# A change to a kernel

A Trainium2 kernel in raw Bass. Each change is traced through the code before it is run; then its result is given, and at the end why.

## The inputs

From the reference program:

~~~python
D_MODEL = 1024
BATCH = 1
SEQ = 256
DEPTH = 2
GRID_W = 64
CTX_LEN = 256
N_EVEN = (DEPTH + 1) // 2
N_ODD = DEPTH // 2
MLSTM_HEADS = 4
MLSTM_DQK = 64
MLSTM_DV = 128
MLSTM_CHUNK = 64
HGRN_HEADS = 4
HGRN_DK = 128
HGRN_DV = 128
HGRN_CHUNK = 32
HYENA_WIDTH = 512
HYENA_GROUPS = 8
HYENA_ORDER = 2
HYENA_EMB = 33
HYENA_FILTER_HIDDEN = 64
HYENA_SHORT = 3
HYENA_TARGET = 1e-2
HYENA_FAST_PCT = 0.3
HYENA_SLOW_PCT = 1.5
RET_HEADS = 4
RET_DQK = 128
RET_DV = 128
RET_CHUNK = 64
ROPE_BASE = 10000.0
N_EXPERTS = 64
TOP_K = 8
EXPERT_HIDDEN = 256
SHARED_HIDDEN = 256
ROUTED_SCALE = 2.5
MOE_BLOCK = 128
DEEPNORM_ALPHA = (2 * DEPTH) ** 0.25
DEEPNORM_BETA = (8 * DEPTH) ** -0.25
EPS = 1e-5
NEG_BIG = -1e30
MLSTM_SPLITS = (MLSTM_HEADS * MLSTM_DQK, MLSTM_HEADS * MLSTM_DQK, MLSTM_HEADS * MLSTM_DV, MLSTM_HEADS * MLSTM_DV, 4 * MLSTM_HEADS)
HGRN_SPLITS = (HGRN_HEADS * HGRN_DK, HGRN_HEADS * HGRN_DV, HGRN_HEADS * HGRN_DK, HGRN_HEADS * HGRN_DK, HGRN_HEADS * HGRN_DV)
~~~

The reference program's inputs, by name, type and shape:

~~~text
x: float32 [1, 256, 1024]
c: float32 [1, 1024]
ctx: float32 [1, 256, 1024]
c_ctx: float32 [1024]
ada_w: float32 [2, 1024, 6144]
ada_b: float32 [2, 6144]
ln_w: float32 [2, 2, 1024]
ln_b: float32 [2, 2, 1024]
even_w_in: float32 [1, 1024, 4112]
mlstm_gate_b: float32 [1, 4, 4]
mlstm_norm_w: float32 [1, 512]
hgrn_lb: float32 [1, 512]
hgrn_norm_w: float32 [1, 512]
even_w_out: float32 [1, 1024, 1024]
odd_w_in: float32 [1, 1024, 3584]
hy_conv_w: float32 [1, 3, 1536]
hy_conv_b: float32 [1, 1536]
hy_f_w1: float32 [1, 33, 64]
hy_f_b1: float32 [1, 64]
hy_f_w2: float32 [1, 64, 64]
hy_f_b2: float32 [1, 64]
hy_f_w3: float32 [1, 64, 64]
hy_f_b3: float32 [1, 64]
hy_f_freq: float32 [1, 64]
hy_f_wout: float32 [1, 64, 2048]
hy_skip: float32 [1, 2, 512]
hy_norm_w: float32 [1, 512]
ret_log_decay: float32 [1, 2, 4]
ret_norm_w: float32 [1, 512]
odd_w_out: float32 [1, 1024, 1024]
router_w: float32 [2, 1024, 64]
router_bias: float32 [2, 64]
exp_w1: float32 [2, 64, 1024, 256]
exp_w3: float32 [2, 64, 1024, 256]
exp_w2: float32 [2, 64, 256, 1024]
sh_w1: float32 [2, 1024, 256]
sh_w3: float32 [2, 1024, 256]
sh_w2: float32 [2, 256, 1024]
~~~

## The kernel

This version passes the check below. Parts that the changes do not touch are left out, as marked.

~~~python
import itertools
import math
from contextlib import ExitStack
from dataclasses import dataclass
import numpy as np
import concourse.bass as bass
from concourse import mybir
P = 128
D = 1024
KT = D // P
T = 512
NT = T // P
CTX = 256
LAT = 256
TW = 512
HEADS = 4
# ... lines 17 to 20 left out
TOPK = 8
# ... lines 22 to 28 left out
DEPTH = 4
# ... lines 30 to 37 left out
HYW = 512
# ... lines 39 to 52 left out
def shape_tables():
    i = np.arange(P)
    ident = np.eye(P, dtype=np.float32)
# ... lines 56 to 60 left out
    slots, half = np.arange(P)[:, None], SB // 2
# ... lines 62 to 111 left out
def new_sem(g, name):
    g.n_sems += 1
    sem = g.nc.alloc_semaphore(f"{name}_{g.n_sems}")
    g.sems.append(sem)
    return sem
# ... lines 117 to 156 left out
class Prefetch:
    def __init__(self, g, take, ctx, name, shape, source):
        self.tile = take(ctx, shape)
        self.loaded, self.source = new_sem(g, f"{name}_loaded"), source
    def start(self, eng):
        eng.dma_start(self.tile[:], self.source).then_inc(self.loaded, 16)
class AdaRows:
    PER_GROUP = 4
    def __init__(self, g, work, slots, bank, rows):
        self.g, self.slots, self.bank, self.rows = g, slots, bank, rows
        self.work = work
        self.pieces = [(i, l, group, part) for i, (l, group) in enumerate(work) for part in range(self.PER_GROUP)]
        self.loaded = [new_sem(g, "ada_w_loaded") for _ in slots]
        self.used, self.copied, self.turned, self.added = (new_sem(g, x) for x in ("ada_w_used", "ada_rows_copied", "ada_turned", "ada_added"))
# ... lines 171 to 183 left out
        bank = self.g.bank[self.bank]
# ... lines 185 to 192 left out
    def copy(self, act, i):
        act.wait_ge(self.used, self.PER_GROUP * (i + 1))
        if i >= len(self.rows):
            act.wait_ge(self.turned, i - len(self.rows) + 1)
        for j in range(4):
            self.g.nc.scalar.activation(self.rows[i % len(self.rows)][32 * j:32 * j + 2], self.g.bank[self.bank][32 * j:32 * j + 2, :],
                                        ACT.Copy).then_inc(self.copied, 1)
    def turn(self, pe, i):
# ... lines 201 to 203 left out
        last.then_inc(self.turned, 1)
    def add(self, dve, i):
        nc, (l, group) = self.g.nc, self.work[i]
        part = slice(group * 16, group * 16 + 16)
        dve.wait_ge(self.turned, i + 1)
        src = self.g.bank[self.bank][:].rearrange("p (c j x) -> p j c x", c=4, x=32)[:, :, :, 0:2]
        nc.vector.tensor_tensor(self.g.mods[:, l, part].rearrange("p (j c) v -> p j c v", j=4), src,
                                self.g.ada_bias[:, l, part].rearrange("p (j c) -> p j c", j=4).unsqueeze(3).broadcast_to([P, 4, 4, 2]), ALU.add).then_inc(self.added, 1)
        dve.wait_ge(self.added, 2 * i + 1)
        scale = {0: 1, 1: 3, 2: 4}[group]
# ... lines 214 to 216 left out
def start_stage(g):
    nc = g.nc
    c_loaded, table_loaded, bias_loaded, h_loaded, act_done, zeroed = (new_sem(g, x) for x in (
        "c_loaded", "tables_loaded", "ada_b_loaded", "h_loaded", "silu_done", "zero_row_ready"))
    with ExitStack() as ctx:
        ring = g.arena.bottom(ctx, [P, 4, 2 * 2048])
        ada = AdaRows(g, [(0, 0)], [ring[:, i] for i in range(4)], 0, [g.ada_rows[:, 0]])
        with nc.Block() as block:
            @block.sync
            def _(sp):
                sp.dma_start(g.c_cols[:], g.dram["c_cols"]).then_inc(c_loaded, 16)
                ada.load(sp)
                sp.dma_start(g.base[:], g.dram["t_base"]).then_inc(table_loaded, 16)
                sp.dma_start(g.ada_bias[:], g.dram["ada_b"].rearrange("l p c -> p l c")).then_inc(bias_loaded, 16)
                sp.dma_start(g.h[:], g.dram["x_all"]).then_inc(h_loaded, 16)
                sp.wait_ge(h_loaded, 16)
            @block.gpsimd
            def _(pool):
                pool.memset(g.zero_row[:], 0.0).then_inc(zeroed, 1)
                pool.memset(g.ada_rows[:], 0.0).then_inc(zeroed, 1)
                pool.wait_ge(zeroed, 2)
            @block.scalar
            def _(act):
                act.wait_ge(c_loaded, 16)
                nc.scalar.activation(g.c_act[:], g.c_cols[:], ACT.Silu).then_inc(act_done, 1)
                act.wait_ge(zeroed, 2)
                ada.copy(act, 0)
            @block.tensor
            def _(pe):
                pe.wait_ge(act_done, 1)
                for n in range(len(ada.pieces)):
                    ada.multiply(pe, n)
                pe.wait_ge(table_loaded, 16)
                ada.turn(pe, 0)
            @block.vector
# ... lines 252 to 264 stand in the diff
        last = g.nc.tensor.matmul(bank[:, j * P:(j + 1) * P], col, g.ident, start=True, stop=True)
# ... lines 266 to 277 stand in the diff
            prefetch.start(sp)
# ... lines 279 to 308 stand in the diff
        self.ring = g.arena.bottom(ctx, [P, self.SLOTS, KT, 512])
        self.loaded = [new_sem(g, "w_in_loaded") for _ in range(self.SLOTS)]
        self.next = 0
    def load(self, eng):
        slot = self.next % self.SLOTS
        eng.dma_start(self.ring[:, slot], self.weights[self.groups[self.next]]).then_inc(self.loaded[slot], 16)
        self.next += 1
    def start(self, eng):
        for _ in self.groups[:self.SLOTS]:
            self.load(eng)
def projection_stage(g, weights, jobs, side=None, prefetched=None):
    nc = g.nc
    produced, squashed, act_evac, dve_evac = (new_sem(g, x) for x in ("proj_produced", "proj_sigmoid", "proj_act_evac", "proj_dve_evac"))
    outs = []
    for gi, (_, kind, tiles, dst, fn) in enumerate(jobs):
        for j in (range(4) if kind == "T" else range(len(tiles))):
# ... lines 325 to 332 left out
    with ExitStack() as ctx:
        w_in = prefetched or InputWeights(g, ctx, weights, [w for w, *_ in jobs])
# ... lines 335 to 341 left out
        with nc.Block() as block:
            @block.sync
            def _(sp):
                for gi in range(w_in.next, len(jobs)):
                    if gi >= SLOTS:
                        sp.wait_ge(produced, last_of[gi - SLOTS] + 1)
                    w_in.load(sp)
                if side:
                    side.sync(sp)
            if side:
                @block.gpsimd
                def _(pool):
                    side.load(pool)
            @block.tensor
            def _(pe):
                for n in range(slots):
# ... lines 358 to 361 left out
                    gi, kind, tiles, j, dst, fn = outs[n]
# ... lines 363 to 382 left out
            def _(act):
                for n in range(slots):
# ... lines 385 to 388 left out
                    gi, kind, tiles, j, dst, fn = outs[n]
                    wd = (tiles[-1] + 1 - tiles[0]) * P if kind == "T" else 512
# ... lines 391 to 401 left out
            def _(dve):
                for n in range(slots):
# ... lines 404 to 407 left out
                    gi, kind, tiles, j, dst, fn = outs[n]
                    wd = (tiles[-1] + 1 - tiles[0]) * P if kind == "T" else 512
# ... lines 410 to 432 left out
class EvenSide:
# ... lines 434 to 439 left out
    def __init__(self, g, ctx, s, room, ring):
# ... lines 441 to 446 left out
        self.loaded, self.made, self.activated, self.step, self.turned, self.act_step, self.moved = (new_sem(g, x) for x in (
# ... lines 448 to 453 left out
        self.side_loaded, self.scored, self.rows_made, self.clamped, self.exped, self.weighted, self.read, self.summed = (new_sem(g, x) for x in (
            "mlstm_w_loaded", "scores_ready", "max_rows_ready", "clamped", "exp_ready", "weights_ready", "values_used", "values_summed"))
        self.mstep, self.var_ready, self.rooted, self.normed, self.mix_turned, self.mix_copied = (new_sem(g, x) for x in (
# ... lines 457 to 460 left out
        self.through = lambda h, d: self.first(h, d) + per[d]
        half = {(d, jj): sum(1 for j, *_ in self.pieces[d] if j // 2 == jj) for d in range(2) for jj in range(2)}
        order = [(0, 0), (1, 0), (0, 1), (1, 1)]
        self.weighed = lambda h, d, jj: h * sum(per) + sum(half[x] for x in order[:order.index((d, jj)) + 1])
        self.link = self.mlink = self.plink = None
# ... lines 466 to 648 left out
        link = self.link = self.link or Chain(dve, self.step)
# ... lines 650 to 701 left out
        link = self.plink = self.plink or Chain(dve, self.pstep)
# ... lines 703 to 776 left out
        link, tri = self.mlink, self.g.lower if d else self.g.upper
# ... lines 778 to 787 left out
        nc, link, g = self.g.nc, self.mlink, self.g
# ... lines 789 to 791 left out
        for half in range(2):
# ... lines 793 to 809 left out
        nc, link, st, y = self.g.nc, self.mlink, self.st, self.y[:]
# ... lines 811 to 817 left out
        nc, link, st, y = self.g.nc, self.mlink, self.st, self.y[:]
# ... lines 819 to 825 left out
def norm_stage(g, y, tiles, groups, center, gate, w_name, mix_base, tag, prefetch=None, rows=()):
    nc = g.nc
    nt = len(tiles)
    width = 512 // groups
    loaded, step, rooted, turned, copied, row_ready, row_copied = (new_sem(g, x) for x in (
        "norm_w_loaded", "norm_step", "norm_root", "mix_turned", "mix_copied", "row_ready", "row_copied"))
    with ExitStack() as ctx:
# ... lines 833 to 836 left out
        with nc.Block() as block:
            @block.sync
            def _(sp):
                sp.dma_start(w[:], g.dram[w_name]).then_inc(loaded, 16)
                if prefetch:
                    prefetch.start(sp)
# ... lines 843 to 862 left out
            def _(act):
                def keep_rows(some):
                    for n in some:
                        act.wait_ge(row_ready, n + 1)
                        nc.scalar.activation(rows[n][-1], g.bank[4 + n % 4][:], ACT.Copy).then_inc(row_copied, 1)
                keep_rows(range(min(4, len(rows))))
                act.wait_ge(step, marks["var"])
                nc.scalar.activation(st[:, 1], st[:, 1], ACT.Sqrt).then_inc(rooted, 1)
                keep_rows(range(4, len(rows)))
                for c in range(4):
                    act.wait_ge(turned, c + 1)
                    nc.scalar.activation(g.mix[:, mix_base + c, tiles[0] * P:(tiles[-1] + 1) * P],
                                         g.bank[c][:, 0:nt * P], ACT.Copy).then_inc(copied, 1)
            @block.tensor
            def _(pe):
                for n, (layer, which, v, half, _) in enumerate(rows):
                    if n >= 4:
                        pe.wait_ge(row_copied, n - 3)
                    mod_row_half(g, layer, which, v, half, g.bank[4 + n % 4]).then_inc(row_ready, 1)
                pe.wait_ge(step, marks["gated"])
                for c in range(4):
                    for n in range(nt):
                        last = nc.tensor.transpose(g.bank[c][:, n * P:(n + 1) * P], y[:, n, c * P:(c + 1) * P], g.ident)
                    last.then_inc(turned, 1)
def hgrn_stage(g, s, prefetch):
# ... lines 888 to 892 left out
    (zeroed, turned, k1_ready, scored, masked, located, stated, state_zeroed, out_ready, added) = (new_sem(g, x) for x in (
        "sc_zeroed", "k1_turned", "k1_ready", "hgrn_scored", "hgrn_masked", "s_loc_ready", "state_ready", "state_zeroed",
        "hgrn_out_ready", "hgrn_added"))
    with ExitStack() as ctx:
# ... lines 897 to 903 left out
        with nc.Block() as block:
            @block.gpsimd
            def _(pool):
                pool.memset(sc, 0.0).then_inc(zeroed, 1)
                pool.wait_ge(zeroed, 1)
            @block.sync
            def _(sp):
                prefetch.start(sp)
            @block.tensor
            def _(pe):
                def turn_keys(n):
# ... lines 915 to 921 left out
                    last.then_inc(turned, 1)
# ... lines 923 to 958 left out
            def _(act):
                for n in range(len(seq)):
                    act.wait_ge(turned, n + 1)
                    if n >= 2:
                        act.wait_ge(located, HEADS * TILE_CH * (n - 1))
                    nc.scalar.activation(k1t[n % 2], g.bank[0][:].rearrange("p (h t) -> p h t", h=HEADS), ACT.Copy).then_inc(k1_ready, 1)
# ... lines 965 to 1001 left out
class Norm:
    y: object
    groups: int
    center: bool
    gate: object
    w_name: str
    rows: list
def tail_stage(g, l, tiles, norm, w_out, z, ln, vt, shift, scale):
    nc = g.nc
    nt = len(tiles)
    streams = range(2) if tiles[0] == 0 else range(1)
    v_rows = g.v_dram[l].rearrange("(n p) d -> n p d", p=P)
    (ln_loaded, router_loaded, produced, used, step, rooted, shifted, stored, turned, copied, scored, squashed, row_made, row_copied) = (
        new_sem(g, x) for x in ("ln_loaded", "router_loaded", "y_produced", "y_used", "ln_step", "ln_root", "v_ready", "v_stored", "v_turned",
                                "v_copied", "router_scored", "router_sigmoid", "row_made", "row_copied"))
    gate_rows = row_halves(l, 5, streams, g.mod_row)
# ... lines 1018 to 1024 stand in the diff
        stats, mv, rw = sb("ln_stats", [P, 2, 2, 6]), sb("ln_mv", [P, 4, 4]), sb("router_w", [P, KT, EXPERTS])
        sq, st, nw = (g.arena.bottom(ctx, shape) for shape in ([P, nt, 512], [P, 2, nt, groups], [P, 512]))
        marks = {}
        w = w_out.tile
        with nc.Block() as block:
            @block.sync
            def _(sp):
                sp.dma_start(nw, g.dram[norm.w_name]).then_inc(norm_loaded, 16)
                sp.dma_start(rw[:], g.dram["router_w"][l]).then_inc(router_loaded, 16)
                sp.wait_ge(mix_turned, nt)
                sp.dma_start(ln, g.dram["ln_rows"][l, 0]).then_inc(ln_loaded, 16)
                load_experts(g, sp, l, 0, LOADED_IN_TAIL[l])
                for n in range(nt):
                    sp.wait_ge(shifted, n + 1)
                    sp.dma_start(v_rows[n], vt[:, n]).then_inc(stored, 16)
                sp.wait_ge(stored, 16 * nt)
            @block.vector
            def _(dve):
                link = Chain(dve, step)
                if norm.center:
                    link(nc.vector.tensor_reduce(st[:, 0], flat, AX.X, ALU.add))
                    link(nc.vector.tensor_scalar(st[:, 0], st[:, 0], 1.0 / width, None, ALU.mult))
                    link(nc.vector.tensor_tensor(flat, flat, st[:, 0].unsqueeze(3).broadcast_to([P, nt, groups, width]), ALU.subtract))
                link(nc.vector.tensor_tensor(sq[:], y, y, ALU.mult))
                link(nc.vector.tensor_reduce(st[:, 1], sq.rearrange("p i (n w) -> p i n w", w=width), AX.X, ALU.add))
                link(nc.vector.tensor_scalar(st[:, 1], st[:, 1], 1.0 / width, EPS, ALU.mult, ALU.add))
                marks["norm"] = link.n
                dve.wait_ge(norm_rooted, 1)
                link(nc.vector.reciprocal(st[:, 1], st[:, 1]))
                for n in range(nt):
                    link(nc.vector.tensor_tensor(flat[:, n], flat[:, n], st[:, 1, n].unsqueeze(2).broadcast_to([P, groups, width]), ALU.mult))
                    if n == 0:
                        dve.wait_ge(norm_loaded, 16)
# ... lines 1058 to 1064 stand in the diff
                    for half in range(2):
                        cols = slice(half * 512, (half + 1) * 512)
                        dve.wait_ge(produced, 2 * n + half + 1)
                        nc.vector.tensor_tensor(zz[:, cols], g.bank[(2 * n + half) % 4][:], g.mod_row[:, v, cols], ALU.mult).then_inc(used, 1)
                    dve.wait_ge(used, 2 * n + 2)
                    link(nc.vector.scalar_tensor_tensor(zz, g.h[:, i], ALPHA, zz, ALU.mult, ALU.add))
                    for half in range(2):
                        link(nc.vector.bn_stats(stats[:, n % 2, half], zz[:, half * 512:(half + 1) * 512]))
# ... lines 1073 to 1077 left out
                    link(nc.vector.tensor_scalar(zz, zz, mv[:, n, 0:1], mv[:, n, 2:3], ALU.subtract, ALU.mult))
                    if n == 0:
# ... lines 1080 to 1085 stand in the diff
            def _(pe):
                def output(n, half):
                    u, i = 2 * n + half, tiles[n]
# ... lines 1089 to 1102 left out
                def turn(n):
                    pe.wait_ge(shifted, n + 1)
                    for half in range(2):
                        if n:
                            pe.wait_ge(copied, 2 * (n - 1) + half + 1)
                        for j in range(4):
                            k = 4 * half + j
                            last = nc.tensor.transpose(g.bank[4 + half][:, j * P:(j + 1) * P], vt[:, n, k * P:(k + 1) * P], g.ident)
                        last.then_inc(turned, 1)
                def score(n):
                    i = tiles[n]
                    pe.wait_ge(copied, 2 * n + 2)
# ... lines 1115 to 1132 stand in the diff
                    if n + 1 < nt:
                        output(n + 1, 0)
# ... lines 1135 to 1141 left out
                for n, (layer, which, v, half, _) in enumerate(gate_rows):
                    mod_row_half(g, layer, which, v, half, g.bank[n]).then_inc(row_made, 1)
            @block.scalar
            def _(act):
# ... lines 1146 to 1160 stand in the diff
                    for half in range(2):
                        act.wait_ge(turned, 2 * n + half + 1)
                        nc.scalar.activation(g.xt[:, 4 * half:4 * half + 4, i * P:(i + 1) * P],
                                             g.bank[4 + half][:].rearrange("p (k t) -> p k t", k=4), ACT.Copy).then_inc(copied, 1)
                    act.wait_ge(scored, n + 1)
                    nc.scalar.activation(g.sig[:, n], g.bank[6 + n % 2][:, 0:EXPERTS], ACT.Sigmoid).then_inc(squashed, 1)
# ... lines 1167 to 1173 stand in the diff
        "ln_loaded", "ln_step", "ln_root", "ln_normed", "diag_made", "y_rows_used", "y_rows_added"))
    BY_PE = 5
    BY_DVE = TOPK - BY_PE
    PAIRS = TOPK // 2
    RING = 13
    fetched = [new_sem(g, f"y_fetched{s}") for s in range(RING)]
    rows = y_dram.rearrange("(n p j k) d -> n j p k d", p=P, j=PAIRS, k=2)
# ... lines 1181 to 1184 left out
    sh_down, sh_down_loaded = rest[:, 0:2 * D], new_sem(g, "sh_down_loaded")
    ln, z = (rest[:, (2 + 2 * i) * D:(4 + 2 * i) * D].rearrange("p (a d) -> p a d", a=2) for i in range(2))
    with ExitStack() as ctx:
# ... lines 1188 to 1193 stand in the diff
        with nc.Block() as block:
            @block.sync
            def _(sp):
                load_expert(sp, sh_down, g.dram["experts"][l * (EXPERTS + 1), W13 // PIECE:]).then_inc(sh_down_loaded, 16)
                for u in range(nt * PAIRS):
                    if u >= RING:
                        n, j = (u - RING) // PAIRS, (u - RING) % PAIRS
                        by_pe = min(2 * j + 2, BY_PE)
                        sp.wait_ge(rows_used, n * BY_PE + by_pe)
                        if 2 * j + 2 > BY_PE:
                            sp.wait_ge(rows_added, n * BY_DVE + 2 * j + 2 - BY_PE)
# ... lines 1205 to 1210 stand in the diff
                for n in range(nt):
                    for m in range(2):
                        for half in range(2):
                            nc.tensor.matmul(g.bank[2 * n + half][:], r["sh_hidden"][m][:, n * P:(n + 1) * P],
                                             sh_down[:, m * D + half * 512:m * D + (half + 1) * 512], start=m == 0, stop=False)
                    for k in range(BY_PE):
                        at, count = piece(n, k)
                        pe.wait_ge(fetched[at], count)
                        pe.wait_ge(diag_made, n * BY_PE + k + 1)
                        for half in range(2):
                            last = nc.tensor.matmul(g.bank[2 * n + half][:], diag[:, n * BY_PE + k], ring[:, at, k % 2, half * 512:(half + 1) * 512],
                                                    start=False, stop=k == BY_PE - 1)
                        last.then_inc(rows_used, 1)
            @block.vector
            def _(dve):
                link = Chain(dve, step)
                def gather_up(n):
                    i, zz = tiles[n], z[:, n % 2]
                    v = 1 if i < 2 else 0
                    for k in range(BY_PE, TOPK):
# ... lines 1231 to 1233 left out
                        if k == BY_PE:
                            nc.vector.tensor_scalar(zz, row, gate, None, ALU.mult).then_inc(rows_added, 1)
                        else:
                            nc.vector.scalar_tensor_tensor(zz, row, gate, zz, ALU.mult, ALU.add).then_inc(rows_added, 1)
# ... lines 1238 to 1249 left out
                def scale(n):
# ... lines 1251 to 1253 left out
                    marks["scale", n] = link.n
                def finish(n):
                    zz = z[:, n % 2]
                    dve.wait_ge(normed, n + 1)
# ... lines 1258 to 1264 stand in the diff
                        finish(n - 1)
                    scale(n)
                finish(nt - 1)
            @block.scalar
            def _(act):
                for n in range(nt):
                    for k in range(BY_PE):
                        nc.scalar.activation(diag[:, n * BY_PE + k], g.ident, ACT.Copy, scale=r["gate"][:, n, k:k + 1]).then_inc(diag_made, 1)
                for n in range(nt):
                    act.wait_ge(step, marks["var", n])
                    nc.scalar.activation(mv[:, n, 3:4], mv[:, n, 2:3], ACT.Sqrt).then_inc(rooted, 1)
                    act.wait_ge(step, marks["scale", n])
                    nc.scalar.activation(z[:, n % 2], z[:, n % 2], ACT.Identity, bias=mv[:, n, 3:4], scale=mv[:, n, 2:3]).then_inc(normed, 1)
# ... lines 1278 to 1286 left out
def routing_stage(g, l, tiles, r):
    nc = g.nc
    nt = len(tiles)
    NB = r["max_blocks"]
    (loaded, step, ranked, marked, indexed, listed, laid, weighed) = (new_sem(g, x) for x in (
        "router_loaded", "router_step", "ranks_ready", "slots_marked",
        "slots_indexed", "slot_list_copied", "slots_laid_out", "scores_picked"))
    sh_loaded, sh_up_ready, sh_silu_ready = (new_sem(g, x) for x in ("shared_loaded", "sh_up_ready", "sh_silu_ready"))
# ... lines 1295 to 1324 left out
            def _(sp):
                sp.dma_start(rb, g.dram["router_b"][l]).then_inc(loaded, 16)
                load_expert(sp, shared[:, 0:W13], experts[0, 0:W13 // PIECE]).then_inc(sh_loaded, 16)
                load_experts(g, sp, l, LOADED_IN_TAIL[l], LOADED_IN_ROUTING[l])
# ... lines 1329 to 1421 left out
            def _(act):
                act.wait_ge(sh_up_ready, 1)
                nc.scalar.activation(silu, g.bank[0][:, 0:n_tok], ACT.Silu).then_inc(sh_silu_ready, 1)
                act.wait_ge(indexed, nt)
                nc.scalar.activation(listing, g.bank[4][0:SB, 0:NB], ACT.Copy).then_inc(listed, 1)
            @block.gpsimd
            def _(pool):
                for n in range(nt):
                    pool.wait_ge(step, marks["slot", n])
                    pool.tensor_tensor(in_slot[:, n % 2], in_slot[:, n % 2], val[:, n].unsqueeze(2).broadcast_to([P, TOPK, SB]), ALU.mult).then_inc(marked, 1)
                for n in range(nt):
                    pool.wait_ge(step, marks["picked"])
                    pool.tensor_tensor(onehot[:, n], onehot[:, n], sig[:, n].unsqueeze(1).broadcast_to([P, TOPK, EXPERTS]), ALU.mult).then_inc(weighed, 1)
def blocks_stage(g, l, n_tok, r, v_dram, y_dram):
# ... lines 1436 to 1438 left out
    gathered, stored = ([new_sem(g, f"{x}{q}") for q in range(DEPTH)] for x in ("gathered", "stored"))
# ... lines 1440 to 1446 left out
    with ExitStack() as ctx:
# ... lines 1448 to 1459 left out
        with nc.Block() as block:
            @block.sync
            def _(sp):
                def load(turn, s):
                    e = turn * SLOTS + s
                    end = sp.value_load(r["ends"][0:1, bass.ds(e - SLOTS, 1)], min_val=0, max_val=r["max_blocks"])
                    sp.wait_ge(y_done, end)
                    sp.sem_inc(loads_sent, 1)
                    load_expert(sp, w[:, s], experts[e]).then_inc(loaded[s], 16)
                load_experts(g, sp, l, LOADED_IN_ROUTING[l], SLOTS - 1)
                sp.wait_ge(sh_up_done, 1)
                load_experts(g, sp, l, SLOTS - 1, SLOTS)
                with sp.Fori(1, WHOLE_TURNS) as turn:
                    for s in range(SLOTS):
                        load(turn, s)
                for s in range(LAST_EXPERTS):
                    load(WHOLE_TURNS, s)
            @block.gpsimd
            def _(pool):
# ... lines 1479 to 1486 left out
                def list_scatter(b, p, q, again=True):
                    if again:
                        pool.wait_ge(stored[q], 16 * p)
                        pool.sem_inc(stores_sent, 1)
                    pool.tensor_copy(sidx[q][:], r["scatter"][:, bass.ds(b, 1)]).then_inc(scatter_listed, 1)
                def scatter(b, q):
# ... lines 1493 to 1495 left out
                    pool.indirect_dma_start(y_halves, bass.IndirectOffsetOnAxis(ap=sidx[q][:], axis=0), y[:, q], None,
                                            bounds_check=2 * TOPK * n_tok - 1, oob_is_err=False).then_inc(stored[q], 16)
                def turned(b):
# ... lines 1499 to 1530 left out
                for q in range(DEPTH):
                    pool.wait_ge(stored[q], 16 * turns)
                    pool.sem_inc(all_stored, 1)
            @block.tensor
            def _(pe):
                def turn_hidden(b):
                    pe.wait_ge(hidden_done, b + 1)
                    nc.tensor.transpose(g.bank[2][:, 0:P], hidden, g.ident).then_inc(hid_turned, 1)
# ... lines 1539 to 1585 left out
            def _(act):
                def squash(b):
                    act.wait_ge(up_done, b + 1)
                    act.wait_ge(hidden_done, b)
                    nc.scalar.activation(silu, g.bank[1][:, 0:P], ACT.Silu).then_inc(silu_done, 1)
                act.wait_ge(sh_up_done, 1)
                nc.scalar.activation(sh_silu, g.bank[SHARED_BANK][:, 0:n_tok], ACT.Silu).then_inc(sh_silu_done, 1)
                turns = all_turns(act)
                act.wait_ge(up_done, 1)
                nc.scalar.activation(silu, g.bank[1][:, 0:P], ACT.Silu).then_inc(silu_done, 1)
                for q in range(1, DEPTH):
                    squash(q)
                with act.Fori(1, turns) as p:
                    for q in range(DEPTH):
                        squash(DEPTH * p + q)
            @block.vector
            def _(dve):
# ... lines 1603 to 1613 left out
                def copy_y(b, p, q, again=True):
                    dve.wait_ge(y_done, b + 1)
                    if again:
                        dve.wait_ge(stored[q], 16 * p)
# ... lines 1618 to 1642 left out
                        turn(p, q)
                for q in range(DEPTH):
# ... lines 1645 to 1651 stand in the diff
    max_blocks = most_blocks(n_tok)
    v_dram, y_dram = g.v_dram[l], g.y_dram[0:TOPK * n_tok]
    with ExitStack() as ctx:
        sb = lambda n, shape, dt=F32: ctx.enter_context(nc.sbuf_tensor(f"moe_{n}{l}", shape, dt))
        r = {"max_blocks": max_blocks, "gate": sb("gate", [P, nt, TOPK]), "gather": sb("gather", [P, max_blocks, 2], U32)[:],
             "scatter": sb("scatter", [P, max_blocks], U32)[:], "sh_hidden": (sb("sh_hidden", [P, n_tok])[:], g.xt[:].rearrange("p k t -> p (k t)")[:, KT * T - n_tok:]),
             "turns": sb("turns", [1, 1], mybir.dt.int32), "befores": sb("befores", [1, EXPERTS], mybir.dt.int32), "lasts": sb("lasts", [1, EXPERTS], mybir.dt.int32),
             "ends": sb("ends", [1, EXPERTS], mybir.dt.int32), "w": g.w,
# ... lines 1660 to 1666 stand in the diff
    with ExitStack() as ctx:
        g.mix = g.arena.top(ctx, [P, KT, T])
# ... lines 1669 to 1673 left out
        with ExitStack() as c3:
# ... lines 1675 to 1683 left out
            s["prep"] = [{"k": late[:, 1, 0], "K1": flat(ff), "D1": late[:, 1, 1], "Q1": flat(qkT), "Q2": flat(e[:, 0]), "dend": dend[:, 0]},
                         {"k": flat(g.mod_row), "K1": flat(fb), "D1": flat(e[:, 1]), "Q1": v1.rearrange("p i h c -> p (i h c)")[:, 0:2048], "Q2": flat(o),
                          "dend": dend[:, 1]}]
            ones = new_sem(g, "v_ones")
            with ExitStack() as c4:
                with nc.Block() as block:
                    @block.gpsimd
                    def _(pool):
# ... lines 1692 to 1698 stand in the diff
                projection_stage(g, g.dram["even_w_in"], [
                    (0, "T", allt, lambda j: (qT if j < 2 else kT)[:, j % 2], "q_scale"),
                    (1, "N", allt, lambda j: v1[:, j, :, 0:P], "heads"),
                    (2, "N", allt, lambda j: o[:, j], "sigmoid"),
                    (3, "T", allt, lambda j: q[:, j], "silu"),
                    (5, "T", allt, lambda j: ff[:, j], "sigmoid"),
                    (6, "T", allt, lambda j: fb[:, j], "sigmoid"),
                    (4, "N", allt, lambda j: v[:, j], "copy"),
                    (7, "N", allt, lambda j: hg[:, j], "silu")],
                    lambda ctx: EvenSide(g, ctx, s, room, [late[:, i].rearrange("p a c -> p (a c)") for i in range(2)]), prefetched=w_in)
# ... lines 1709 to 1711 left out
        shift, scale, z = (x.rearrange("p (v d) -> p v d", v=2) for x in (late[:, 1, 1], flat(v), flat(q)))
        norm = Norm(y, HEADS, False, hg, "hgrn_norm_w",
# ... lines 1714 to 1717 left out
class HyenaShifts:
    def __init__(self, g, ctx, u):
        self.g, self.u = g, u
        self.rows = g.nc.dram_tensor("hy_padded", (3, LAT + 2, HYW), F32, kind="Internal").ap()
        last = g.arena.bottom(ctx, [P, 2 * HYW])
# ... lines 1723 to 1727 left out
        self.cleared = new_sem(g, "hy_ends_cleared")
        self.kept = [new_sem(g, "hy_stream_kept") for _ in range(3)]
        self.shifted = [new_sem(g, "hy_shifted") for _ in range(3)]
    def clear_ends(self, eng):
        for row in (0, LAT + 1):
            eng.dma_start(self.rows[:, row], self.g.zero_row[:]).then_inc(self.cleared, 16)
    def move(self, eng, turn, stream):
        rows = self.rows[stream]
        eng.dma_start(rows[1:LAT + 1].rearrange("(i p) c -> p i c", p=P), self.u[:, :, stream]).then_inc(self.kept[stream], 16)
        if turn == 0:
            eng.wait_ge(self.cleared, 32)
        eng.wait_ge(self.kept[stream], 16)
        eng.dma_start(self.prev[stream], rows[0:LAT].rearrange("(i p) c -> p i c", p=P)).then_inc(self.shifted[stream], 16)
        eng.dma_start(self.nxt[stream], rows[2:LAT + 2].rearrange("(i p) c -> p i c", p=P)).then_inc(self.shifted[stream], 16)
class HyenaFilters:
# ... lines 1743 to 1751 left out
    def __init__(self, g, ctx, filt, then, shifts):
# ... lines 1753 to 1758 left out
        self.loaded, self.made, self.stepped, self.sines, self.decayed = (new_sem(g, x) for x in (
# ... lines 1760 to 1762 left out
        self.link = None
# ... lines 1764 to 1769 left out
        for prefetch in self.then:
# ... lines 1771 to 1806 left out
        link = self.link = self.link or Chain(dve, self.stepped)
# ... lines 1808 to 1829 left out
def hyena_stage(g, u, filt, tables, shifts):
    nc = g.nc
    step = new_sem(g, "hy_step")
    uspec, kspec, kcopied, pointed, inv = (new_sem(g, x) for x in (
        "u_spectrum", "k_spectrum", "k_copied", "spec_ready", "conv_ready"))
    with ExitStack() as ctx:
        sb = lambda n, shape: g.arena.bottom(ctx, shape)
        prev, nxt, shifted = shifts.prev, shifts.nxt, shifts.shifted
# ... lines 1838 to 1845 left out
        with nc.Block() as block:
            @block.vector
            def _(dve):
                link = Chain(dve, step)
                def convolve(stream):
                    part = slice(stream * HYW, (stream + 1) * HYW)
                    dve.wait_ge(shifted[stream], 32)
# ... lines 1853 to 1912 left out
            def _(act):
                for order in range(2):
                    for c in range(2):
                        for f in range(2):
                            act.wait_ge(kspec, 4 * order + 2 * c + f + 1)
                            nc.scalar.activation(ker[:, order, c, f], g.bank[4 * order + 2 * c + f][:], ACT.Copy).then_inc(kcopied, 1)
class RetentionSide:
    BANKS, TAIL = 8, 0
    def __init__(self, g, work, decays, q, k):
# ... lines 1922 to 1927 left out
        self.rope_loaded = new_sem(g, "rope_loaded")
# ... lines 1929 to 1931 left out
        self.loaded, self.exped, self.stepped = (new_sem(g, x) for x in ("ret_loaded", "ret_exp", "ret_step"))
        self.link = None
# ... lines 1934 to 1946 left out
    def act(self, act, h):
# ... lines 1948 to 1953 left out
        for d, dst in enumerate((self.decays[:, h], self.back[:, h % 2])):
            self.g.nc.scalar.activation(dst, self.delta[:, d], ACT.Exp, scale=self.lg[:, d, h:h + 1]).then_inc(self.exped, 1)
    def rotate(self, dve, src, i, output):
        nc, link = self.g.nc, self.link
# ... lines 1958 to 1975 left out
        nc, link = self.g.nc, self.link or Chain(dve, self.stepped)
        self.link = link
# ... lines 1978 to 1984 left out
def retention_stage(g, q, k, v, y, e, prefetch):
    nc = g.nc
    turned, copied, scored, weighted, summed, ycopied = (new_sem(g, x) for x in (
        "qk_turned", "qk_copied", "ret_scored", "ret_weighted", "ret_summed", "ret_copied"))
    with ExitStack() as ctx:
        sb = lambda n, shape: g.arena.bottom(ctx, shape)
        qT, kT = sb("qT", [P, HEADS, LAT]), sb("kT", [P, HEADS, T])
        with nc.Block() as block:
            @block.sync
            def _(sp):
                prefetch.start(sp)
# ... lines 1996 to 2008 left out
            def _(pe):
                for h in range(HEADS):
# ... lines 2011 to 2015 left out
                    last.then_inc(turned, 1)
# ... lines 2017 to 2019 left out
                    last.then_inc(turned, 1)
# ... lines 2021 to 2031 left out
            def _(act):
                for h in range(HEADS):
                    act.wait_ge(turned, 2 * h + 1)
                    nc.scalar.activation(qT[:, h], g.bank[2 * (h % 2)][:, 0:LAT], ACT.Copy, scale=float(P) ** -0.5).then_inc(copied, 1)
                    act.wait_ge(turned, 2 * h + 2)
                    nc.scalar.activation(kT[:, h], g.bank[2 * (h % 2) + 1][:], ACT.Copy).then_inc(copied, 1)
            @block.vector
            def _(dve):
                for h in range(HEADS):
                    for j in range(NT):
                        dve.wait_ge(scored, h * NT + j // 2 * 2 + 2)
                        nc.vector.tensor_tensor(e[:, h, j], e[:, h, j], g.bank[2 * (h % 2) + j // 2][:, (j % 2) * LAT:(j % 2 + 1) * LAT], ALU.mult).then_inc(weighted, 1)
                    if h >= 1:
                        finish(dve, h - 1)
                finish(dve, HEADS - 1)
def odd_layer(g):
    nc = g.nc
    allt, lat = list(range(NT)), [2, 3]
    with ExitStack() as ctx:
        g.mix = g.arena.top(ctx, [P, KT, T])
        with ExitStack() as c2:
            sb = lambda n, shape: g.arena.bottom(c2, shape)
            u, filt = sb("hy_u", [P, 2, 3, HYW]), sb("hy_filt", [P, 2, 2, 2, HYW])
            tables = {name: Prefetch(g, g.arena.bottom, c2, f"hy_{name}", shape, g.dram[source]) for name, shape, source in (
                ("conv", [P, 4, 3 * HYW], "hy_conv"), ("dft", [P, 8 * LAT], "t_dft"), ("skip", [P, 2, HYW], "hy_skip"))}
# ... lines 2057 to 2063 stand in the diff
            hyena_stage(g, u[:], filt, tables, shifts)
            norm_stage(g, u[:, :, 2], lat, HYW // GROUP, False, None, "hy_norm_w", 0, "y")
        w_out = Prefetch(g, g.arena.top, ctx, "w_out1", [P, KT, D], g.dram["odd_w_out"])
        pair = g.arena.top(ctx, [P, 2, 2, 512])
        rg, y = pair[:, 0], pair[:, 1]
        with ExitStack() as c2:
# ... lines 2070 to 2072 left out
            projection_stage(g, g.dram["odd_w_in"], [
                (3, "N", lat, lambda j: q[:, j], "copy"),
                (4, "N", allt, lambda j: k[:, j], "copy"),
                (5, "N", allt, lambda j: v[:, j], "copy"),
# ... lines 2077 to 2083 stand in the diff
    g.nc, g.dram, g.n_sems, g.sems = nc, dram, 0, []
    with ExitStack() as ctx:
        sb = lambda n, shape: ctx.enter_context(nc.sbuf_tensor(n, shape, F32))
        g.h = sb("h", [P, NT, D])
        g.xt = sb("xt", [P, KT, T])
# ... lines 2089 to 2091 left out
        g.mods = sb("mods", [P, 2, MODS * KT, 2])
        g.mod_row = sb("mod_row", [P, 2, D])
        g.ident, g.upper, g.lower = (g.base[:, i * P:(i + 1) * P] for i in range(3))
# ... lines 2095 to 2101 left out
        g.bank = [ctx.enter_context(nc.psum_tensor(f"bank{i}", [P, 512], F32)) for i in range(8)]
        g.y_dram = nc.dram_tensor("y_rows", (T * TOPK, D), F32, kind="Internal").ap()
        g.v_dram = [nc.dram_tensor(f"v_tokens{l}", (n, D), F32, kind="Internal").ap() for l, n in enumerate((T, LAT))]
# ... lines 2105 to 2113 left out
        recycle_sems(g)
        moe(g, 0, list(range(NT)))
# ... lines 2116 to 2128 stand in the diff
    i = {k: np.asarray(v) for k, v in i.items()}
    L = 2
# ... lines 2131 to 2136 left out
    ln = np.stack([i["ln_w"], i["ln_b"]], 2)
    a["ln_rows"] = np.broadcast_to(ln[:, :, None], (L, 2, P, 2, D))
    we = i["even_w_in"][0]
    groups, gates = np.concatenate([we[:, :1536], we[:, 1552:]], 1), we[:, 1536:1552]
# ... lines 2141 to 2179 left out
~~~

## The check

Each version is built for the chip and then run in the instruction-level simulator with its race detector on. The run must end, and the outputs must be finite and agree with the reference within bounds. A version can fail by a data race, a semaphore race, a deadlock, NaN or inf, wrong values, a read of memory that it has not written, or a refusal by the build. The simulator fills memory that was never written with NaN and refuses most reads of bytes that still belong to an earlier tile.

## Change 1, to the kernel above

~~~diff
--- before.py
+++ after.py
@@ -252,13 +252,6 @@
             def _(dve):
                 dve.wait_ge(bias_loaded, 16)
                 ada.add(dve, 0)
-def mod_rows(g, l, which):
-    for v in range(2):
-        for k in range(KT):
-            col = g.mods[:, l, which * KT + k, v:v + 1].broadcast_to([P, P])
-            last = g.nc.tensor.matmul(g.bank[4 + 2 * v + k // 4][:, (k % 4) * P:(k % 4 + 1) * P], col, g.ident,
-                                      start=True, stop=True)
-    return last
 def mod_row_half(g, l, which, v, half, bank):
     for j in range(4):
         col = g.mods[:, l, which * KT + 4 * half + j, v:v + 1].broadcast_to([P, P])
@@ -266,12 +259,11 @@
     return last
 def row_halves(l, which, streams, tile):
     return [(l, which, v, half, tile[:, v, half * 512:(half + 1) * 512]) for v in streams for half in range(2)]
-def modulate_stage(g, l, shift, scale, tiles, rows, prefetch):
+def modulate_stage(g, l, shift, scale, prefetch):
     nc = g.nc
-    t0, n = tiles[0] * P, len(tiles) * P
-    streams = [(1, 0, CTX), (0, CTX, T)] if tiles[0] == 0 else [(0, CTX, T)]
-    turned, modulated, row_ready, row_copied = (new_sem(g, x) for x in ("turned", "modulated", "row_ready", "row_copied"))
+    turned, by_act, by_dve = (new_sem(g, x) for x in ("turned", "modulated_by_act", "modulated_by_dve"))
     mods = g.mods[:, l]
+    streams = ((1, 0, CTX), (0, CTX, T))
     with nc.Block() as block:
         @block.sync
         def _(sp):
@@ -279,30 +271,23 @@
         @block.tensor
         def _(pe):
             for k in range(KT):
-                if k >= 4:
-                    pe.wait_ge(modulated, len(streams) * (k - 3))
-                for i in tiles:
-                    last = nc.tensor.transpose(g.bank[k % 4][:, i * P:(i + 1) * P], g.h[:, i, k * P:(k + 1) * P], g.ident)
+                for i in range(NT):
+                    last = nc.tensor.transpose(g.bank[k][:, i * P:(i + 1) * P], g.h[:, i, k * P:(k + 1) * P], g.ident)
                 last.then_inc(turned, 1)
-            if rows is not None:
-                mod_rows(g, l, rows).then_inc(row_ready, 1)
         @block.scalar
         def _(act):
-            for k in range(KT):
+            for k in range(0, KT, 2):
                 act.wait_ge(turned, k + 1)
                 for v, a, b in streams:
-                    nc.scalar.activation(g.xt[:, k, a:b], g.bank[k % 4][:, a:b], ACT.Identity,
-                                         bias=mods[:, shift * KT + k, v:v + 1],
-                                         scale=mods[:, scale * KT + k, v:v + 1]).then_inc(modulated, 1)
+                    nc.scalar.activation(g.xt[:, k, a:b], g.bank[k][:, a:b], ACT.Identity, bias=mods[:, shift * KT + k, v:v + 1],
+                                         scale=mods[:, scale * KT + k, v:v + 1]).then_inc(by_act, 1)
         @block.vector
         def _(dve):
-            if rows is None:
-                return
-            dve.wait_ge(row_ready, 1)
-            for v in range(2):
-                for half in range(2):
-                    nc.vector.tensor_copy(g.mod_row[:, v, half * 512:(half + 1) * 512],
-                                          g.bank[4 + 2 * v + half][:]).then_inc(row_copied, 1)
+            for k in range(1, KT, 2):
+                dve.wait_ge(turned, k + 1)
+                for v, a, b in streams:
+                    nc.vector.tensor_scalar(g.xt[:, k, a:b], g.bank[k][:, a:b], mods[:, scale * KT + k, v:v + 1],
+                                            mods[:, shift * KT + k, v:v + 1], ALU.mult, ALU.add).then_inc(by_dve, 1)
 class InputWeights:
     def __init__(self, g, ctx, weights, groups, slots=3):
         self.weights, self.groups, self.SLOTS = weights, groups, slots
@@ -1018,7 +1003,7 @@
     norm_loaded, norm_rooted, mix_turned, mix_copied, mod_ready, mod_copied = (new_sem(g, x) for x in (
         "norm_w_loaded", "norm_root", "mix_turned", "mix_copied", "mod_row_ready", "mod_row_copied"))
     y, groups, rows = norm.y, norm.groups, norm.rows
-    width = 512 // groups
+    width, early = 512 // groups, 2 * len(streams)
     flat = y.rearrange("p i (n w) -> p i n w", w=width)
     with ExitStack() as ctx:
         sb = lambda n, shape: ctx.enter_context(nc.sbuf_tensor(f"{n}{l}", shape, F32))
@@ -1058,7 +1043,7 @@
                     link(nc.vector.tensor_tensor(y[:, n], y[:, n], nw, ALU.mult))
                     link(nc.vector.tensor_tensor(y[:, n], y[:, n], norm.gate[:, n], ALU.mult))
                     marks["mixed", n] = link.n
-                dve.wait_ge(mod_copied, len(rows))
+                dve.wait_ge(mod_copied, early)
                 for n, i in enumerate(tiles):
                     v = 1 if i < 2 else 0
                     zz = z[:, n % 2]
@@ -1080,6 +1065,8 @@
                         dve.wait_ge(ln_loaded, 16)
                     link(nc.vector.tensor_tensor(zz, zz, ln[:, 0], ALU.mult))
                     link(nc.vector.tensor_tensor(g.h[:, i], zz, ln[:, 1], ALU.add))
+                    if n == 0:
+                        dve.wait_ge(mod_copied, len(rows))
                     link(nc.vector.tensor_tensor(vt[:, n], g.h[:, i], scale[:, v], ALU.mult))
                     nc.vector.tensor_tensor(vt[:, n], vt[:, n], shift[:, v], ALU.add).then_inc(shifted, 1)
             @block.tensor
@@ -1115,18 +1102,28 @@
                     for k in range(KT):
                         last = nc.tensor.matmul(g.bank[6 + n % 2][:, 0:EXPERTS], g.xt[:, k, i * P:(i + 1) * P], rw[:, k], start=k == 0, stop=k == KT - 1)
                     last.then_inc(scored, 1)
-                for n, (layer, which, v, half, _) in enumerate(rows):
-                    if n >= 4:
-                        pe.wait_ge(mod_copied, n - 3)
-                    mod_row_half(g, layer, which, v, half, g.bank[4 + n % 4]).then_inc(mod_ready, 1)
-                pe.wait_ge(mod_copied, len(rows))
+                def make_row(n):
+                    layer, which, v, half, _ = rows[n]
+                    if n >= early:
+                        pe.wait_ge(mod_copied, max(early, n - 1))
+                    mod_row_half(g, layer, which, v, half, g.bank[4 + (n if n < early else n % 2)]).then_inc(mod_ready, 1)
+                for n in range(early):
+                    make_row(n)
                 for n in range(2):
+                    if n == 0:
+                        pe.wait_ge(mod_copied, early)
                     turn_mix(n)
                 pe.wait_ge(w_out.loaded, 16)
                 output(0, 0)
                 for n in range(2, nt):
                     turn_mix(n)
+                half_way = (early + len(rows)) // 2
+                for n in range(early, half_way):
+                    make_row(n)
                 output(0, 1)
+                for n in range(half_way, len(rows)):
+                    make_row(n)
+                pe.wait_ge(mod_copied, len(rows))
                 pe.wait_ge(mix_copied, nt)
                 pe.wait_ge(router_loaded, 16)
                 for n in range(nt):
@@ -1146,15 +1143,14 @@
                 def keep_rows(some):
                     for n in some:
                         act.wait_ge(mod_ready, n + 1)
-                        nc.scalar.activation(rows[n][-1], g.bank[4 + n % 4][:], ACT.Copy).then_inc(mod_copied, 1)
-                early = len(rows) * 2 // 3
+                        nc.scalar.activation(rows[n][-1], g.bank[4 + (n if n < early else n % 2)][:], ACT.Copy).then_inc(mod_copied, 1)
                 keep_rows(range(early))
                 act.wait_ge(step, marks["norm"])
                 nc.scalar.activation(st[:, 1], st[:, 1], ACT.Sqrt).then_inc(norm_rooted, 1)
-                keep_rows(range(early, len(rows)))
                 for n, i in enumerate(tiles):
                     act.wait_ge(mix_turned, n + 1)
                     nc.scalar.activation(g.mix[:, 4:8, i * P:(i + 1) * P], g.bank[6 + n % 2][:].rearrange("p (c t) -> p c t", c=4), ACT.Copy).then_inc(mix_copied, 1)
+                keep_rows(range(early, len(rows)))
                 for n, i in enumerate(tiles):
                     act.wait_ge(step, marks[n])
                     nc.scalar.activation(mv[:, n, 3:4], mv[:, n, 2:3], ACT.Sqrt).then_inc(rooted, 1)
@@ -1167,7 +1163,7 @@
                 for n, (*_, tile) in enumerate(gate_rows):
                     act.wait_ge(row_made, n + 1)
                     nc.scalar.activation(tile, g.bank[n][:], ACT.Copy).then_inc(row_copied, 1)
-def expert_residual_stage(g, l, tiles, r, y_dram):
+def expert_residual_stage(g, l, tiles, r, y_dram, out):
     nc = g.nc
     nt = len(tiles)
     (ln_loaded, step, rooted, normed, diag_made, rows_used, rows_added) = (new_sem(g, x) for x in (
@@ -1188,6 +1184,7 @@
         sb = lambda n, shape: ctx.enter_context(nc.sbuf_tensor(f"xln_{n}{l}", shape, F32))
         stats, mv = sb("stats", [P, 2, 2, 6]), sb("mv", [P, 4, 4])
         marks = {}
+        kept, ready = new_sem(g, "out_stored"), new_sem(g, "tile_ready")
         def piece(n, k):
             u = n * PAIRS + k // 2
             return u % RING, 16 * (u // RING + 1)
@@ -1205,6 +1202,11 @@
                     sp.dma_start(ring[:, u % RING], rows[u // PAIRS, u % PAIRS]).then_inc(fetched[u % RING], 16)
                     if u == 0:
                         sp.dma_start(ln, g.dram["ln_rows"][l, 1]).then_inc(ln_loaded, 16)
+                if out is not None:
+                    for n, i in enumerate(tiles):
+                        sp.wait_ge(ready, n + 1)
+                        sp.dma_start(out[0, n * P:(n + 1) * P], g.h[:, i]).then_inc(kept, 16)
+                    sp.wait_ge(kept, 16 * nt)
             @block.tensor
             def _(pe):
                 pe.wait_ge(sh_down_loaded, 16)
@@ -1258,7 +1260,7 @@
                     if n == 0:
                         dve.wait_ge(ln_loaded, 16)
                     link(nc.vector.tensor_tensor(zz, zz, ln[:, 0], ALU.mult))
-                    link(nc.vector.tensor_tensor(g.h[:, tiles[n]], zz, ln[:, 1], ALU.add))
+                    nc.vector.tensor_tensor(g.h[:, tiles[n]], zz, ln[:, 1], ALU.add).then_inc(ready, 1)
                 for n in range(nt):
                     gather_up(n)
                     if n:
@@ -1645,7 +1647,7 @@
                     turn(turns - 1, q, q < DEPTH - 1)
                 copy_y(DEPTH * turns - 1, turns - 1, DEPTH - 1)
                 dve.wait_ge(sh_hidden_done, 1)
-def moe(g, l, tiles):
+def moe(g, l, tiles, out=None):
     nc = g.nc
     nt = len(tiles)
     n_tok = nt * P
@@ -1660,7 +1662,7 @@
              "expert_loaded": g.expert_loaded[l]}
         routing_stage(g, l, tiles, r)
         blocks_stage(g, l, n_tok, r, v_dram, y_dram)
-        expert_residual_stage(g, l, tiles, r, y_dram)
+        expert_residual_stage(g, l, tiles, r, y_dram, out)
 def even_layer(g):
     nc = g.nc
     allt = list(range(NT))
@@ -1692,7 +1694,7 @@
                         pool.memset(v1[:, :, :, P:P + 1], 1.0).then_inc(ones, 1)
                         pool.wait_ge(ones, 1)
                 w_in = InputWeights(g, c4, g.dram["even_w_in"], [0, 1, 2, 3, 5, 6, 4, 7], 2)
-                modulate_stage(g, 0, 0, 1, allt, None, w_in)
+                modulate_stage(g, 0, 0, 1, w_in)
                 rows = [flat(x) for x in (g.mix, q, v)]
                 room = {"B": rows[0][:, 0:2 * T], "a": rows[0][:, 2 * T:4 * T], "m": rows[0][:, 4 * T:6 * T], "ones": rows[0][:, 6 * T:8 * T],
                         "x": rows[1][:, 0:2 * T], "e": rows[1][:, 2 * T:4 * T], "lf": rows[2][:, 0:2 * T]}
@@ -2057,7 +2059,7 @@
             shifts = HyenaShifts(g, c2, u[:])
             with ExitStack() as c3:
                 w_in = InputWeights(g, c3, g.dram["odd_w_in"], list(STREAM_ORDER))
-                modulate_stage(g, 1, 0, 1, allt, 2, w_in)
+                modulate_stage(g, 1, 0, 1, w_in)
                 projection_stage(g, g.dram["odd_w_in"], [
                     (i, "N", lat, (lambda i: lambda j: u[:, j, i])(i), "copy") for i in STREAM_ORDER],
                     lambda ctx: HyenaFilters(g, ctx, filt, tables.values(), shifts), prefetched=w_in)
@@ -2077,7 +2079,7 @@
                 (6, "N", lat, lambda j: rg[:, j], "silu")], lambda _: RetentionSide(g, w_out.tile[:].rearrange("p k d -> p (k d)"), decays, q, k))
             retention_stage(g, q, k, v, y, decays, w_out)
         shift, scale = (g.arena.top(ctx, [P, 1, D]) for _ in range(2))
-        norm = Norm(y, HEADS, True, rg, "ret_norm_w", row_halves(1, 4, range(1), scale) + row_halves(1, 3, range(1), shift))
+        norm = Norm(y, HEADS, True, rg, "ret_norm_w", row_halves(1, 2, range(1), g.mod_row) + row_halves(1, 4, range(1), scale) + row_halves(1, 3, range(1), shift))
         tail_stage(g, 1, lat, norm, w_out, g.arena.top(ctx, [P, 2, D]), pair.rearrange("p a i c -> p a (i c)"), g.h[:, 0:2], shift, scale)
 def build(nc, dram, out):
     g = Net()
@@ -2116,13 +2118,7 @@
         recycle_sems(g)
         odd_layer(g)
         recycle_sems(g)
-        moe(g, 1, [2, 3])
-        stored = new_sem(g, "out_stored")
-        with nc.Block() as block:
-            @block.sync
-            def _(sp):
-                sp.dma_start(out.rearrange("b (i p) d -> p (b i) d", p=P), g.h[:, 2:4]).then_inc(stored, 16)
-                sp.wait_ge(stored, 16)
+        moe(g, 1, [2, 3], out)
 def on_rows(a):
     return np.ascontiguousarray(np.broadcast_to(a[..., None, :, :] if a.ndim > 1 else a[None, None, :], a.shape[:-2] + (P,) + a.shape[-2:] if a.ndim > 1 else (P, 1) + a.shape))
 def layout(i):
~~~

### Trace

1. The hunks in order.
- `mod_rows` goes.
- `modulate_stage` loses `tiles` and `rows`. PE fills banks 0 to 7, ACT takes the even banks, DVE the odd ones. Semaphores: `turned`, `by_act`, `by_dve`.
- `tail_stage`: `early = 2 * len(streams)`. DVE waits for `early` rows, then for all rows before `scale` is used.
- Tail PE: rows are split into three groups on banks 4 to 7, then 4 and 5. ACT copies the later rows after the mix copies.
- `expert_residual_stage`: `out`, semaphores `kept` and `ready`. The last add loses `link`, and SP stores `out` per tile.
- `moe` gains `out`. The odd norm rows gain `row_halves(1, 2, range(1), g.mod_row)`. The final store block in `build` goes.

2. Modulation, PE against the readers. At k=0, four transposes write `g.bank[0]` columns 0 to 511 and the last increments `turned` to 1. ACT waits for 1 and reads bank 0. At k=1, DVE waits for 2 and reads bank 1. At k=7, DVE waits for 8. Does PE return to a bank that is being read? `g.bank[k]` names each bank once, so the removed `modulated` wait has no job left. ACT and DVE never name the same bank, so the collision rule in the Trainium skill's PSUM page is met.

3. Modulation, operands. DVE `tensor_scalar` has one PSUM tensor input and an fp32 SBUF output. Its two pointer scalars are `[P,1]` fp32 from `mods`. The skill's VectorE page wants a common dtype for the two, and they share one. The operation is x times scale plus shift, the same value as ACT's Identity with scale and bias. The streams are columns 0:256 with v=1 and 256:512 with v=0, as before for `allt`. Successive DVE writes are disjoint slices of `g.xt`.

4. Who waits for the last `g.xt` writes? `by_act` and `by_dve` have no waiter, so the block exit must order them. The old text reveals what that exit does: its waits on `modulated` stopped at `len(streams) * 4`, while the k=4 to 7 activations wrote `g.xt` for the next stage's PE. That cross-engine order came from the block exit alone, and the new DVE writes need the same boundary. It is not printed itself; the evidence is indirect but specific.

5. `g.mod_row` in layer 1. The old stage filled it for both v; the new rows fill v=0 only, in two halves. The tail runs with `tiles=[2,3]`, so `v = 1 if i < 2 else 0` gives 0 for both. Row 1,2 comes from `g.mods` of layer 1, which the old code read earlier still. Here `early` is 2, exactly those two rows, and DVE's `dve.wait_ge(mod_copied, early)` precedes `g.mod_row[:, v, cols]`. No v=1 read remains in this tail.

6. `g.mod_row` in layer 0. `streams` is `range(2)`, so `early` is 4. DVE then relies on the first four entries of `rows` being the `mod_row` halves. The list stands at lines left out (1714 to 1717); neither its order nor its length is visible. This remains an open risk.

7. Row banks, layer 1, 6 rows, `half_way` = 4. Rows 0 and 1 go to banks 4 and 5. PE waits for `mod_copied` 2, then turns mix 0 and 1 (banks 6 and 7 by ACT's read). Row 2: waits for max(2,1)=2, bank 4. Row 3: waits for 2, bank 5. Row 4: waits for 3, bank 4, whose row 2 is the third copy. Row 5: waits for 4, bank 5, whose row 3 is the fourth. ACT's index expression is the same.

8. Row banks, layer 0, if there are 12 rows. Rows 0 to 3 use banks 4 to 7. `pe.wait_ge(mod_copied, early)` clears 6 and 7 before `turn_mix(0)`. Row 4 waits for 4 and uses bank 4; row 6 waits for 5, row 4's copy. Row 11 waits for 10, row 9's copy, bank 5. Then PE waits for every copy before `turn` reuses banks 4 and 5, and for `mix_copied` nt before `score` uses 6 and 7. `output` writes banks 0 to 3 by DVE's index. No overlap.

9. Can the new order deadlock? ACT: early copies, `marks["norm"]`, Sqrt, all nt mix copies, later rows, then `marks[n]`. The mix copies need `turn_mix(0..nt-1)`, all of which PE issues before `make_row(early)`. Rows after `half_way` follow `output(0, 1)`, which is u=1 and reuses no bank; the body of `output` is left out. DVE at n=0 needs `produced` 2, given by that output before the last rows. Its root needs ACT past `keep_rows(range(early, len(rows)))`, which needs only PE's rows. DVE's late `mod_copied` wait comes after that. The waits run forward.

10. `shift` and `scale` are first read in the `vt` operations, after `dve.wait_ge(mod_copied, len(rows))` at n=0. For n=1 and later the same count stands. SP's `ln` load still starts at `mix_turned` nt, and in layer 1 it overwrites `pair`, whose y and rg are consumed by then. ACT's later rows write `scale` and `shift`, separate arena tiles there.

11. The last add in `finish`. Is its input zz complete? `link(nc.vector.tensor_tensor(zz, zz, ln[:, 0], ALU.mult))` issues the instruction before `link` is called, so `Chain` can place its wait only after it. The tail's `link(... vt ...)` followed by an unlinked `vt` add depends on that wait. So the read-after-write is covered.

12. What follows the unlinked add? `finish(0)` reads z slot 0; `gather_up(2)` writes slot 0 again. Between them lies `scale(1)`, which precedes `marks["scale", n] = link.n`; its own operations are left out. That line suggests that `scale(1)` holds linked operations, and `Chain`'s wait on the increment of a later Vector operation covers the unlinked add too, so the old reads likely precede the new writes. That page's stale-data warning concerns reads after writes, and nothing later in the stage needs `g.h[:, tiles[n]]` except SP. Marks use `link.n`, so losing one link per tile shifts both sides together.

13. Layer 0 has `out=None`: `ready` climbs to 4 unwaited. The final `g.h[:, 3]` write again leans on the block exit of step 4, before the layer-1 transposes. A `recycle_sems` follows. The tail's `row_copied` increments likewise have no printed waiter, so such a leftover semaphore is not new in kind.

14. Output. SP waits for `ready` 1, stores `g.h[:, 2]` to `out[0, 0:128]`, waits for 2, stores `g.h[:, 3]` to `out[0, 128:256]`, and waits for `kept` 32. The shapes are [128, 1024] on both sides. Both DMAs share `kept`, but only the full total is waited for, so no partial count is trusted. Ring loads come first on SP and do not depend on `ready`. The old rearranged store maps to the same rows.

15. Weighing. No printed line yields a cycle, a bank conflict or an uninitialised read. The riskiest new access is DVE's read of `g.mod_row` after only `early` copies. In layer 1, `row_halves(1, 2, range(1), g.mod_row)` placed first closes it; in layer 0 the order is unseen. Next is the unlinked final add, resting on the block exit. The forecast is a pass, with a race over `mod_row` as the main alternative.

Verdict before the run: it passes the check (chance of passing: 85 in 100).

### Result

The version passed the check. It also gave the right result on a Trainium2 chip.

## Why change 1 passed

A near version failed with a data race:

~~~text
PsumBankConflict: PSUM bank conflict (core 0): Activation READ(bank0) and the earlier DVE READ(bank0) both use PSUM bank 0, partitions 0-31, and nothing orders them: the earlier instruction is DVE instruction #3 and engine Activation is only synchronized with DVE instructions through #2.
[cut]
~~~

From that version to this one:

~~~diff
--- before.py
+++ after.py
@@ -262,6 +262,7 @@
 def modulate_stage(g, l, shift, scale, prefetch):
     nc = g.nc
-    turned, modulated, shifted = (new_sem(g, x) for x in ("turned", "ctx_modulated", "latents_modulated"))
+    turned, by_act, by_dve = (new_sem(g, x) for x in ("turned", "modulated_by_act", "modulated_by_dve"))
     mods = g.mods[:, l]
+    streams = ((1, 0, CTX), (0, CTX, T))
     with nc.Block() as block:
         @block.sync
@@ -271,22 +272,21 @@
         def _(pe):
             for k in range(KT):
-                if k >= 8:
-                    pe.wait_ge(modulated, k - 7)
-                    pe.wait_ge(shifted, k - 7)
                 for i in range(NT):
-                    last = nc.tensor.transpose(g.bank[k % 8][:, i * P:(i + 1) * P], g.h[:, i, k * P:(k + 1) * P], g.ident)
+                    last = nc.tensor.transpose(g.bank[k][:, i * P:(i + 1) * P], g.h[:, i, k * P:(k + 1) * P], g.ident)
                 last.then_inc(turned, 1)
         @block.scalar
         def _(act):
-            for k in range(KT):
+            for k in range(0, KT, 2):
                 act.wait_ge(turned, k + 1)
-                nc.scalar.activation(g.xt[:, k, 0:CTX], g.bank[k % 8][:, 0:CTX], ACT.Identity,
-                                     bias=mods[:, shift * KT + k, 1:2], scale=mods[:, scale * KT + k, 1:2]).then_inc(modulated, 1)
+                for v, a, b in streams:
+                    nc.scalar.activation(g.xt[:, k, a:b], g.bank[k][:, a:b], ACT.Identity, bias=mods[:, shift * KT + k, v:v + 1],
+                                         scale=mods[:, scale * KT + k, v:v + 1]).then_inc(by_act, 1)
         @block.vector
         def _(dve):
-            for k in range(KT):
+            for k in range(1, KT, 2):
                 dve.wait_ge(turned, k + 1)
-                nc.vector.tensor_scalar(g.xt[:, k, CTX:T], g.bank[k % 8][:, CTX:T], mods[:, scale * KT + k, 0:1],
-                                        mods[:, shift * KT + k, 0:1], ALU.mult, ALU.add).then_inc(shifted, 1)
+                for v, a, b in streams:
+                    nc.vector.tensor_scalar(g.xt[:, k, a:b], g.bank[k][:, a:b], mods[:, scale * KT + k, v:v + 1],
+                                            mods[:, shift * KT + k, v:v + 1], ALU.mult, ALU.add).then_inc(by_dve, 1)
 class InputWeights:
     def __init__(self, g, ctx, weights, groups, slots=3):
~~~

The change most easily breaks in `modulate_stage`, where ACT and DVE now both evacuate the transposes from PSUM with no semaphore between them. Two loops keep that right: ACT runs `for k in range(0, KT, 2)` and DVE runs `for k in range(1, KT, 2)`, each on `g.bank[k]`. Every bank therefore has one reader, and that reader's `wait_ge(turned, k + 1)` puts it behind PE's writes. PE uses each of the eight banks once.

The near version split by columns instead. Both engines ran `for k in range(KT)` on `g.bank[k % 8]`, ACT taking `0:CTX` and DVE `CTX:T`. Both waited for the same `turned` count, and neither waited for the other. The message names an Activation read and a DVE read of bank 0, partitions 0-31, with nothing ordering them. Disjoint columns do not help. The deciding rule is in the Trainium skill's PSUM page: two engines on one bank and quadrant at once collide, reads against reads included. The message applies the same rule.

In the tail, `pe.wait_ge(mod_copied, max(early, n - 1))` guards banks 4 and 5 when they are reused, and `dve.wait_ge(mod_copied, early)` guards the first read of `mod_row`.

The trace in hindsight. The forecast was right. Step 2 decided it: ACT and DVE "never name the same bank", which is exactly what the near version broke.

Recounted for layer 1: 6 rows, `early` 2, `half_way` 4, with waits 2, 2, 3, 4 for rows 2 to 5, as step 7 says.

Step 4 (block exit), step 6 (order of the layer 0 rows), step 8 (assumed 12 rows) and step 11 (the wait inside `Chain`) rested on inference or left-out lines. Steps 12 and 13 lean on unseen parts too. The pass, with correct values, settles the `mod_row` order in layer 0 and the orders after the block exits as far as the checker sees. The simulator pass alone would not settle them for the chip; the chip run gave the right result.

To carry over. When PSUM evacuation is divided between ACT and DVE, list the bank and partitions each engine touches: unless semaphores order them, the split must be by bank or quadrant, since disjoint columns of one bank collide even when both only read.
